# A change to a kernel

A Trainium2 kernel in raw Bass. Each change is traced through the code before it is run; then its result is given, and at the end why.

## The inputs

From the reference program:

~~~python
D_MODEL = 1024
BATCH = 1
SEQ = 512
DEPTH = 2
N_SUB = 3
HALF_STEP = 0.5
D_FF = 2816
CONV_WIDTH = 4
EPS = 1e-6
LRU_WIDTH = D_MODEL
LRU_HEADS = 8
LRU_BLOCK = LRU_WIDTH // LRU_HEADS
LRU_C = 8.0
SSD_WIDTH = D_MODEL
SSD_HEADDIM = 64
SSD_HEADS = SSD_WIDTH // SSD_HEADDIM
SSD_GROUPS = 2
SSD_STATE = 128
SSD_CHUNK = 128
SSD_CONV_DIM = SSD_WIDTH + 2 * SSD_GROUPS * SSD_STATE
HYB_SPLITS = (LRU_WIDTH, 2 * LRU_WIDTH, 2 * LRU_WIDTH + SSD_WIDTH, 2 * LRU_WIDTH + SSD_WIDTH + SSD_CONV_DIM)
HYB_IN = HYB_SPLITS[-1] + SSD_HEADS
HYB_OUT = LRU_WIDTH + SSD_WIDTH
MLSTM_WIDTH = 2 * D_MODEL
MLSTM_HEADS = 4
MLSTM_HEADDIM = MLSTM_WIDTH // MLSTM_HEADS
MLSTM_QKV_BLOCK = 4
MLSTM_CHUNK = 64
N_EVEN = (DEPTH + 1) // 2
N_ODD = DEPTH // 2
DEPTH_2 = 1
HEAD_DIM = 64
ATTN_GROUPS = ((128, 1), (512, 4), (2048, 16))
ATTN_HEADS_PER_GROUP = 4
ATTN_HEADS = ATTN_HEADS_PER_GROUP * len(ATTN_GROUPS)
ATTN_WIDTH = ATTN_HEADS * HEAD_DIM
ATTN_BLOCK = 128
ROPE_THETA = 500000.0
def setup_inputs(seed=0):
    out = dict(first_inputs(seed))
    for name, value in second_inputs(seed + 1).items():
        if name != "x":
            out[name + "_2"] = value
    return out
def setup_inputs(seed=0):
    import zlib
    import numpy as np
    out = dict(_drawn_inputs(seed))
    spreads = {}
    factors = {'lru_ba': 8.0,
     'lru_bx': 8.0,
     'ssd_conv_b': 2.992,
     'ssd_d': 3.202,
     'mlstm_conv_b': 3.139,
     'mlstm_norm_g': 2.741,
     'mlstm_skip': 4.074,
     'norm_mix_post_2': 3.839,
     'norm_ffn_pre_2': 3.513,
     'norm_ffn_post_2': 4.148,
     'iclr_a0_2': 5.989,
     'gn_w_2': 4.386,
     'gn_b_2': 8.0}
    for name, (base, spread) in spreads.items():
        noise = np.random.default_rng([zlib.crc32(name.encode()), seed]).standard_normal(out[name].shape)
        drawn = base * np.exp(spread * noise) if base else spread * noise
        out[name] = __import__('jax').numpy.asarray(drawn.astype(out[name].dtype))
    for name, factor in factors.items():
        out[name] = (out[name] * factor).astype(out[name].dtype)
    return out
~~~

## The kernel

This version passes the check below. Parts that the changes do not touch are left out, as marked.

~~~python
from contextlib import ExitStack, contextmanager, nullcontext
import numpy as np
import concourse.bass as bass
from concourse import mybir
F32 = mybir.dt.float32
F32R = mybir.dt.float32r
I32 = mybir.dt.int32
ALU = mybir.AluOpType
ACT = mybir.ActivationFunctionType
AX_X = mybir.AxisListType.X
P = 128
S = 512
# ... lines 13 to 32 left out
ML_H = 4
MLC = 2 * D // P
HC = MLC // ML_H
# ... lines 36 to 61 left out
        self.sem, self.base = sem, 0
# ... lines 63 to 76 left out
    K.stage_sems = []
# ... lines 78 to 82 left out
    K.stage_sems = None
def open_block(K):
    K.block_scope = K.nc.Block()
    K.block = K.block_scope.__enter__()
def close_block(K):
    K.block_scope.__exit__(None, None, None)
    K.block = None
    if K.retired:
        retire(K, K.retired)
        K.retired = []
# ... lines 93 to 96 left out
def setup(nc, ctx, dram):
    K = Core()
    K.nc, K.dram, K.ctx = nc, dram, ctx
    K.top = [nc.sbuf_base]
# ... lines 101 to 104 left out
        K.top[0] = (K.top[0] + 31) // 32 * 32
# ... lines 106 to 108 left out
    K.at, K.sb = at, sb
    K.stage_sems, K.block, K.retired = None, None, []
    def sem(name):
        if K.stage_sems is None:
            return ctx.enter_context(nc.semaphore(name))
        K.stage_sems.append(nc.alloc_semaphore(name=name))
        return K.stage_sems[-1]
    K.sem = sem
    K.count = lambda name: Count(K.sem(name))
    K.cols_at, ncols = column_map()
    K.x = sb("residual", [P, DC, S])
    K.h_at = (K.top[0] + 31) // 32 * 32
    K.h_hi = sb("h_hi", [P, DC, S], F32R)
    K.h_lo_at = (K.top[0] + 31) // 32 * 32
    K.h_lo = sb("h_lo", [P, DC, S], F32R)
    K.w_raw_at = (K.top[0] + 31) // 32 * 32
    K.w_raw = sb("w_raw", [P, RING, KB_MAX * P])
    K.w_hi_at = (K.top[0] + 31) // 32 * 32
    K.w_hi = sb("w_hi", [P, SPLIT, KB_MAX * P], F32R)
    K.w_lo_at = (K.top[0] + 31) // 32 * 32
    K.w_lo = sb("w_lo", [P, SPLIT, KB_MAX * P], F32R)
    K.cols = sb("cols", [P, ncols])
    K.consts = sb("consts", [P, NCONST])
    K.mods = sb("mods", [P, 192])
    K.gain = sb("gain", [P, DC])
    K.coef = sb("coef", [P, DC])
    K.c_act = sb("c_act", [P, 16])
    K.c_turn = sb("c_turn", [P, ADA_TURNS * DC])
    K.arena = (K.top[0] + 31) // 32 * 32
    K.ident = K.consts[:, 0:P]
    K.ones = K.consts[:, P:2 * P]
    K.causal = K.consts[:, 2 * P:3 * P]
    K.ps = [nc.alloc_psum_tensor(f"bank{i}", [P, S], F32) for i in range(8)]
    K.w_loaded = [K.sem(f"w_loaded{i}") for i in range(RING)]
    K.hi_done = K.count("w_hi_done")
    K.lo_done = K.count("w_lo_done")
    K.tile_mm = K.count("tile_mm")
    K.bank_free = K.count("bank_free")
    K.ada_loaded, K.ada_base = [K.sem(f"ada_loaded{i}") for i in range(2)], 0
    K.ada_step, K.ada_mm, K.ada_out = K.count("ada_step"), K.count("ada_mm"), K.count("ada_out")
    K.sq_done, K.sq_added = K.count("sq_done"), K.count("sq_added")
    K.rms_sum, K.rms_step, K.rms_root, K.rms_row = (K.count("rms_" + n) for n in ("sum", "step", "root", "row"))
    K.scaled, K.h_hi_done, K.h_ready, K.x_written = (K.count(n) for n in ("h_scaled", "h_hi_done", "h_ready", "x_written"))
    K.rs, K.pad4 = sb("rms_rs", [P, NT]), sb("rms_pad", [P, NT])
    K.final_small = [sb(n, [P, NT]) for n in ("final_r", "final_both")]
    K.t = at("h_scaled", [P, DC, S], F32, K.h_lo_at)
    K.arena = (K.top[0] + 31) // 32 * 32
    K.coef_done = K.count("coef_done")
    K.silu_done, K.gu_hi_done, K.gu_lo_done = K.count("silu_done"), K.count("gu_hi_done"), K.count("gu_lo_done")
    K.tile0 = 0
# ... lines 159 to 161 left out
def col(K, name, i=0, n=1):
    a, _ = K.cols_at[name]
    return K.cols[:, a + i:a + i + n]
def load_tile(K, sp, w, kb, t, slot, value):
    if value is not None:
        sp.wait_ge(K.lo_done.sem, value)
    sp.dma_start(K.w_raw[:, slot, 0:kb * P], w[bass.ds(t, 1)].rearrange("o p n -> p (o n)")).then_inc(K.w_loaded[slot], 16)
def split_hi(K, act, kb, slot, half, g):
    act.wait_ge(K.w_loaded[slot], 16 * (g // RING + 1) if isinstance(g, int) else (g + (RING - slot)) * (16 // RING))
    act.wait_ge(K.tile_mm.sem, g + PRIMED - 1)
    K.nc.scalar.activation(K.w_hi[:, half, 0:kb * P], K.w_raw[:, slot, 0:kb * P], ACT.Copy).then_inc(K.hi_done.sem, 1)
def split_lo(K, dve, kb, slot, half, g):
    dve.wait_ge(K.hi_done.sem, g + PRIMED + 1)
    K.nc.vector.tensor_tensor(K.w_lo[:, half, 0:kb * P], K.w_raw[:, slot, 0:kb * P],
                              K.w_hi[:, half, 0:kb * P].bitcast(F32), ALU.subtract).then_inc(K.lo_done.sem, 1)
# ... lines 177 to 187 left out
def gemm(K, w, kb, n_tiles, nxt, mm, pe_wait, act_evac=None, dve_evac=None, turn=4, post=None, side=None, head=None, squares=None, fetched=RING, fetch=RING, aside=None, slots_free=None, dve_first=None):
# ... lines 189 to 193 left out
    with one_block(K) as block:
        @block.sync
        def _(sp):
# ... lines 197 to 206 left out
            def body(i, last):
                for j in range(turn):
# ... lines 209 to 211 left out
                    elif nxt is not None and j - turn + RING < fetch:
# ... lines 213 to 219 left out
        def _(act):
            if head:
                head.act(act, lambda: split_hi(K, act, kb, 1 % RING, 1 % SPLIT, g0 + 1))
            def body(i, last):
                for j in range(turn):
# ... lines 225 to 230 left out
                    elif nxt is not None:
# ... lines 232 to 238 left out
        def _(dve):
# ... lines 240 to 243 left out
            def body(i, last):
                for j in range(turn):
# ... lines 246 to 251 left out
                    elif nxt is not None:
# ... lines 253 to 259 left out
        def _(pe):
            if head:
                head.pe(pe)
            def weights(j, k):
                return K.w_hi[:, j % SPLIT, k * P:(k + 1) * P], K.w_lo[:, j % SPLIT, k * P:(k + 1) * P]
# ... lines 265 to 325 left out
    for c in (K.hi_done, K.lo_done, K.tile_mm):
# ... lines 327 to 331 left out
        self.K, self.group, self.turn = K, group, 0
# ... lines 333 to 349 left out
        K, v = self.K, self.K.nc.vector
# ... lines 351 to 372 left out
        K = self.K
# ... lines 374 to 379 left out
        K = self.K
# ... lines 381 to 385 left out
def first_block(K, first):
# ... lines 387 to 398 left out
    K.sq_added.base = PRIMED
    with nc.Block() as block:
# ... lines 401 to 412 left out
        def _(act):
            act.wait_ge(loaded, 32)
            nc.scalar.activation(K.c_act[:], K.cols[:, K.cols_at["c"][0]:K.cols_at["c"][0] + 16], ACT.Silu).then_inc(silu_done, 1)
            nc.scalar.activation(tiny[:, 4:5], K.consts[:, 0:1], ACT.Copy).then_inc(K.hi_done.sem, PRIMED)
            act.wait_ge(K.tile_mm.sem, PRIMED)
            split_hi(K, act, first[1], 0, 0, 0)
            act.wait_ge(x_loaded, 16)
            for c in range(DC):
                squares.by_act(act, K.x[:, c:c + 1, :], c, c % 2)
        @block.gpsimd
        def _(pool):
            nc.gpsimd.memset(tiny[:, 7:8], 0.0).then_inc(K.sq_added.sem, PRIMED)
            squares.clear(pool)
            for c in range(DC - 1):
                squares.add(pool, c, c % 2)
        @block.vector
        def _(dve):
            v = nc.vector
            v.memset(tiny[:, 0:1], 0.0).then_inc(K.lo_done.sem, PRIMED)
            v.memset(tiny[:, 1:2], 0.0).then_inc(K.tile_mm.sem, PRIMED)
            v.memset(tiny[:, 2:3], 0.0).then_inc(K.bank_free.sem, PRIMED)
            v.memset(tiny[:, 3:4], 0.0).then_inc(K.ada_out.sem, 1)
            for n, c in enumerate((K.prod_done, K.conv_step)):
                v.memset(tiny[:, 5 + n:6 + n], 0.0).then_inc(c.sem, 2 * PRIMED)
            dve.wait_ge(silu_done, 1)
            own = ADA_FIRST - (ADA_GROUPS - ADA_TURNS)
            turns = K.c_turn[:].rearrange("p (t k) -> p t k", k=DC)
            v.tensor_copy(turns[:, 0:own, :], K.c_act[:, None, 0:DC].to_broadcast([P, own, DC]))
            v.tensor_copy(turns[:, own:, :], K.c_act[:, None, DC:2 * DC].to_broadcast([P, ADA_TURNS - own, DC]))
            link = Chain(dve, step)
            for n, g in enumerate(range(ADA_UP_FRONT)):
                dve.wait_ge(ada_loaded[n], 16)
                for k in range(2 * ADA_TILES):
                    block_k = ada[n][:, k // 2, (k % 2) * S:(k % 2 + 1) * S]
                    if k == 0:
                        link(v.tensor_scalar(acc[:, n], block_k, K.c_act[:, k:k + 1], None, ALU.mult))
                    else:
                        link(v.scalar_tensor_tensor(acc[:, n], block_k, K.c_act[:, k:k + 1], acc[:, n], ALU.mult, ALU.add))
            split_lo(K, dve, first[1], 0, 0, 0)
            dve.wait_ge(reduced, n_up)
            for n, g in enumerate(range(ADA_UP_FRONT)):
                a = K.cols_at["ada_b"][0] + 4 * g
                v.tensor_tensor(K.mods[:, 4 * g:4 * g + 4], mod_ps[:, 4 * n:4 * n + 4], K.cols[:, a:a + 4], ALU.add).then_inc(out, 1)
            dve.wait_ge(out, n_up)
        @block.tensor
        def _(pe):
            pe.wait_ge(loaded, 32)
            for n in range(n_up):
                pe.wait_ge(step.sem, 2 * ADA_TILES * (n + 1))
                for m in range(4):
                    last = nc.tensor.matmul(mod_ps[:, 4 * n + m:4 * n + m + 1], acc[:, n, m * P:(m + 1) * P],
                                            K.ones[:, 0:1], start=True, stop=True)
                last.then_inc(reduced, 1)
    for c in (K.hi_done, K.lo_done, K.tile_mm, K.bank_free):
        c.base = PRIMED
    K.ada_out.base = 1
    squares.advance()
    for c in (K.prod_done, K.conv_step):
        c.base = 2 * PRIMED
class Squares:
    def __init__(self, K, name, base, per=2, gain=None):
        self.K, self.per = K, per
        self.gain = K.cols_at[gain][0] if gain else None
        self.n = 2 if gain else 1
        self.sq = [K.at(f"sq_{name}{n}", [P, 2, S], F32, base + 3 * n * S * 4) for n in range(self.n)]
        self.acc = [K.at(f"sq_acc_{name}{n}", [P, S], F32, base + (3 * n + 2) * S * 4) for n in range(self.n)]
    def clear(self, pool):
        for acc in self.acc:
            self.K.nc.gpsimd.memset(acc[:], 0.0).then_inc(self.K.sq_added.sem, 1)
    def by_act(self, act, src, o, slot):
        A = self.K.nc.scalar.activation
        act.wait_ge(self.K.sq_added.sem, self.K.sq_added(self.n * o))
        A(self.sq[0][:, slot:slot + 1, :], src, ACT.Square).then_inc(self.K.sq_done.sem, 1)
        if self.gain is not None:
            A(self.sq[1][:, slot:slot + 1, :], src, ACT.Square, scale=self.K.cols[:, bass.ds(self.gain + o, 1)]).then_inc(self.K.sq_done.sem, 1)
    def by_dve(self, dve, src, o, slot):
        dve.wait_ge(self.K.sq_added.sem, self.K.sq_added(o))
        self.K.nc.vector.tensor_tensor(self.sq[0][:, slot:slot + 1, :], src, src, ALU.mult).then_inc(self.K.sq_done.sem, 1)
    def add(self, pool, o, slot):
        K = self.K
        for n in range(self.n):
            pool.wait_ge(K.sq_done.sem, K.sq_done(self.n * o + n + 1))
            pool.wait_ge(K.sq_added.sem, K.sq_added(self.n * o + n + 1))
            K.nc.gpsimd.tensor_tensor(self.acc[n][:], self.acc[n][:], self.sq[n][:, slot, :], ALU.add).then_inc(K.sq_added.sem, 1)
    def advance(self):
        self.K.sq_done.base += DC * self.n
# ... lines 499 to 507 stand in the diff
        pe.wait_ge(K.sq_added.sem, K.sq_added(0))
        for n, (acc, _) in enumerate(self.parts):
# ... lines 510 to 525 stand in the diff
        K.nc.scalar.activation(K.rs[:], K.ps[self.SUM][:, 0:NT], ACT.Sqrt, bias=col(K, "eps"), scale=1.0 / D).then_inc(K.rms_root.sem, 1)
    def rms_dve(self, dve):
        K, v = self.K, self.K.nc.vector
        dve.wait_ge(K.rms_root.sem, K.rms_root(1))
        v.reciprocal(K.rs[:], K.rs[:]).then_inc(K.rms_step.sem, 1)
    def rms_advance(self):
        K = self.K
        for c in (K.rms_sum, K.rms_step, K.rms_root, K.rms_row):
            c.base += 1
class Modulated(Rms):
    def __init__(self, K, gain, scale, shift):
        super().__init__(K)
        self.gain, self.scale, self.shift = gain, scale, shift
    def pe(self, pe):
        self.rms_pe(pe)
    def act(self, act, second_weights):
        K = self.K
        self.rms_act(act)
        second_weights()
        for c in range(DC):
            act.wait_ge(K.scaled.sem, K.scaled(c + 1))
            K.nc.scalar.activation(K.h_hi[:, c, :], K.t[:, c, :], ACT.Identity, bias=self.shift[:, c:c + 1]).then_inc(K.h_hi_done.sem, 1)
    def dve(self, dve, second_weights):
        K, v = self.K, self.K.nc.vector
        dve.wait_ge(K.bank_free.sem, K.bank_free(0))
        if K.x_written.base:
            dve.wait_ge(K.x_written.sem, K.x_written(0))
        v.scalar_tensor_tensor(K.gain[:], self.scale, 1.0, self.gain, ALU.add, ALU.mult).then_inc(K.x_written.sem, 1)
        self.rms_dve(dve)
        second_weights()
        dve.wait_ge(K.x_written.sem, K.x_written(1))
        dve.wait_ge(K.rms_row.sem, K.rms_row(1))
        for c in range(DC):
            v.scalar_tensor_tensor(K.t[:, c, :], K.x[:, c, :], K.gain[:, c:c + 1], K.ps[self.ROW][:], ALU.mult, ALU.mult).then_inc(K.scaled.sem, 1)
        for c in range(DC):
            dve.wait_ge(K.h_hi_done.sem, K.h_hi_done(c + 1))
            v.scalar_tensor_tensor(K.h_lo[:, c, :], K.t[:, c, :], self.shift[:, c:c + 1], K.h_hi[:, c, :].bitcast(F32),
                                   ALU.add, ALU.subtract).then_inc(K.h_ready.sem, 1)
    def advance(self):
        self.rms_advance()
        self.K.x_written.base += 1
# ... lines 567 to 573 stand in the diff
        self.own_root, self.own_r, self.own_row, self.own_copied, self.own_scaled = (K.sem(f"final_{n}") for n in ("root", "r", "row", "row_copied", "scaled"))
        self.r, self.both = K.final_small
    def pe(self, pe):
        K, mm = self.K, self.K.nc.tensor.matmul
        self.rms_pe(pe)
        for t in range(NT):
            last = mm(K.ps[self.OWN][:, t * P:(t + 1) * P], self.r[:, t:t + 1].to_broadcast([P, P]), K.ident, start=True, stop=True)
        last.then_inc(self.own_row, 1)
    def rms_act(self, act):
        K, A = self.K, self.K.nc.scalar.activation
        act.wait_ge(K.rms_sum.sem, K.rms_sum(1))
        A(self.r[:], K.ps[self.SUM][:, 0:NT], ACT.Sqrt, bias=col(K, "eps"), scale=1.0 / D).then_inc(self.own_root, 1)
        act.wait_ge(self.own_r, 3)
        A(K.rs[:], self.both[:], ACT.Sqrt, bias=col(K, "eps"), scale=1.0 / D).then_inc(K.rms_root.sem, 1)
    def rms_dve(self, dve):
        K, v = self.K, self.K.nc.vector
        dve.wait_ge(K.x_written.sem, K.x_written(1))
        v.tensor_tensor(K.gain[:], K.gain[:], self.final, ALU.mult).then_inc(K.x_written.sem, 1)
        dve.wait_ge(self.own_root, 1)
        v.reciprocal(self.r[:], self.r[:]).then_inc(self.own_r, 1)
        dve.wait_ge(self.own_r, 1)
        v.tensor_tensor(self.both[:], self.r[:], K.ps[self.SUM][:, NT:2 * NT], ALU.mult).then_inc(self.own_r, 1)
        dve.wait_ge(self.own_r, 2)
        v.tensor_tensor(self.both[:], self.both[:], self.r[:], ALU.mult).then_inc(self.own_r, 1)
        dve.wait_ge(K.rms_root.sem, K.rms_root(1))
        v.reciprocal(K.rs[:], K.rs[:]).then_inc(self.own_r, 1)
        dve.wait_ge(self.own_r, 4)
        v.tensor_tensor(K.rs[:], K.rs[:], self.r[:], ALU.mult).then_inc(K.rms_step.sem, 1)
        dve.wait_ge(K.x_written.sem, K.x_written(2))
    def act(self, act, second_weights):
        super().act(act, second_weights)
        act.wait_ge(self.own_row, 1)
        self.K.nc.scalar.activation(self.row[:], self.K.ps[self.OWN][:], ACT.Copy).then_inc(self.own_copied, 1)
    def loads(self, sp):
        pass
    def loads_last(self, sp):
        pass
    def pe_last(self, pe):
        pass
    def act_last(self, act):
        pass
    def pool(self, pool):
        K = self.K
        pool.wait_ge(self.own_copied, 1)
        pool.wait_ge(K.scaled.sem, K.scaled(DC))
        for c in range(DC):
            K.nc.gpsimd.tensor_tensor(K.x[:, c, :], K.x[:, c, :], self.row[:], ALU.mult).then_inc(self.own_scaled, 1)
            pool.wait_ge(self.own_scaled, c + 1)
            K.nc.gpsimd.tensor_scalar(K.x[:, c, :], K.x[:, c, :], self.final[:, c:c + 1], None, ALU.mult)
    def advance(self):
        super().advance()
        self.K.x_written.base += 1
def norm(K, name, src, gain, gate, squares=None, store=None):
    nc = K.nc
    rms = Rms(K)
    t = K.t
    with one_block(K) as block:
        @block.tensor
        def _(pe):
            rms.rms_pe(pe)
        @block.scalar
        def _(act):
            rms.rms_act(act)
            if squares:
                for c in range(DC):
                    act.wait_ge(K.x_written.sem, K.x_written(c + 2))
                    squares.by_act(act, K.x[:, c:c + 1, :], c, c % 2)
        if squares:
            @block.gpsimd
            def _(pool):
                pool.wait_ge(K.rms_row.sem, K.rms_row(1))
                squares.clear(pool)
                for c in range(DC - 1):
                    squares.add(pool, c, c % 2)
        if store:
            @block.sync
            def _(sp):
                for c in range(DC):
                    sp.wait_ge(K.x_written.sem, K.x_written(c + 2))
                    sp.dma_start(K.dram["out"][:, c, :], K.x[:, c, :]).then_inc(store, 16)
                sp.wait_ge(store, 16 * DC)
        @block.vector
        def _(dve):
            v = nc.vector
            v.tensor_tensor(K.gain[:], gain, gate, ALU.mult).then_inc(K.x_written.sem, 1)
            rms.rms_dve(dve)
            dve.wait_ge(K.rms_row.sem, K.rms_row(1))
            dve.wait_ge(K.x_written.sem, K.x_written(1))
            for c in range(DC):
                v.scalar_tensor_tensor(t[:, c, :], src[:, c, :], K.gain[:, c:c + 1], K.ps[rms.ROW][:], ALU.mult, ALU.mult).then_inc(K.scaled.sem, 1)
                dve.wait_ge(K.scaled.sem, K.scaled(c + 1))
                v.tensor_tensor(K.x[:, c, :], K.x[:, c, :], t[:, c, :], ALU.add).then_inc(K.x_written.sem, 1)
    rms.rms_advance()
    K.x_written.base += DC + 1
    K.scaled.base += DC
    if squares:
        squares.advance()
def swiglu(K, name, w_gu, w_down, nxt, head, gate, ada=None, double=False):
    nc = K.nc
    sil_done, guhi_done = K.silu_done, K.gu_hi_done
    gu_hi = K.at(f"{name}_gu_hi", [P, FC, S], F32R, K.arena)
    gu_lo = K.at(f"{name}_gu_lo", [P, FC, S], F32R, K.arena + FC * S * 4)
    sil = K.at(f"{name}_sil_t", [P, 2, S], F32, K.arena + 2 * FC * S * 4)
    prod = K.at(f"{name}_prod_t", [P, 2, S], F32, K.arena + 2 * FC * S * 4 + 2 * S * 4)
    side = Modulation(K, ada, K.arena + 2 * FC * S * 4 + 4 * S * 4) if ada else None
    done = K.prod_done
    def mm(k, j):
        return K.h_hi[:, k, :], K.h_lo[:, k, :], j, k == 0, k == DC - 1
    def pe_wait(pe, i, j, t):
        if j % 2 == 0:
            pe.wait_ge(done.sem, done(2 * i + j // 2 - 1))
    def act_evac(act, i, j, t, mm_done):
        f = 2 * i + j // 2
        if j % 2 == 0:
            act.wait_ge(K.tile_mm.sem, mm_done)
            act.wait_ge(done.sem, done(f - 1))
            nc.scalar.activation(sil[:, j // 2, :], K.ps[j][:], ACT.Silu).then_inc(sil_done.sem, 1)
        else:
            act.wait_ge(done.sem, done(f + 1))
            nc.scalar.activation(gu_hi[:, bass.ds(f, 1), :], prod[:, j // 2:j // 2 + 1, :], ACT.Copy).then_inc(guhi_done.sem, 1)
    def dve_evac(dve, i, j, t, mm_done):
        f = 2 * i + j // 2
        if j % 2 == 1:
            dve.wait_ge(K.tile_mm.sem, mm_done)
            dve.wait_ge(sil_done.sem, sil_done(f + 1))
            nc.vector.tensor_tensor(prod[:, j // 2, :], sil[:, j // 2, :], K.ps[j][:], ALU.mult).then_inc(done.sem, 1)
            dve.wait_ge(guhi_done.sem, guhi_done(f + 1))
            nc.vector.tensor_tensor(gu_lo[:, bass.ds(f, 1), :], prod[:, j // 2:j // 2 + 1, :],
                                    gu_hi[:, bass.ds(f, 1), :].bitcast(F32), ALU.subtract).then_inc(K.gu_lo_done.sem, 1)
    gemm(K, w_gu, DC, 2 * FC, (w_down, KB_MAX), mm, pe_wait, act_evac, dve_evac, side=side, head=head)
    low = K.gu_lo_done(0)
    for c in (done, sil_done, guhi_done, K.gu_lo_done):
        c.base += FC
    def mm2(k, j):
        kc = (j % 2) * KB_MAX + k
        return gu_hi[:, kc, :], gu_lo[:, kc, :], j // 2, kc == 0, kc == FC - 1
    project(K, w_down, KB_MAX, 2, mm2, nxt, gate, 0.5, Squares(K, name, K.h_at, gain="final_g" if double else None), side=side,
            ready=lambda pe, j: pe.wait_ge(K.gu_lo_done.sem, low + FC - 1 + j % 2))
def root_table(K, act):
    K.nc.scalar.activation(K.pad4[:], K.consts[:, 0:NT], ACT.Sqrt)
def project(K, w, kb, tpo, mm, nxt, gate, half, squares, turn=4, side=None, ready=None):
# ... lines 715 to 742 left out
def conv_evacs(K, raw, dst, dst0, o0, weights, bias, n_all, ring=True, lead=CONV - 1):
# ... lines 744 to 769 left out
def stream_out(K, w, n, nxt, act_evac, dve_evac=None, post=None, head=None, squares=None, fetched=RING, fetch=RING, aside=None, slots_free=None, ready=None, bank0=0):
# ... lines 771 to 777 left out
    gemm(K, w, DC, n, nxt, mm, pe_wait, act_evac, dve_evac, post=post, head=head, squares=squares,
         fetched=fetched, fetch=fetch, aside=aside, slots_free=slots_free)
# ... lines 780 to 1045 left out
    ps = [[K.ps[4 * g + n] for n in range(4)] for g in range(SSD_G)]
# ... lines 1047 to 1142 left out
def hybrid_out(K, proj, GATE, nxt, gate):
# ... lines 1144 to 1150 left out
    sq_done, sum_done, r_done, root_done, v_done, hi_done = (K.sem(f"hyb_{k}") for k in ("sq", "sum", "r", "root", "v", "hi"))
# ... lines 1152 to 1154 left out
    with one_block(K) as block:
        @block.scalar
        def _(act):
            for g in range(SSD_G):
                nc.scalar.activation(sq[:, per * g:per * (g + 1), :], proj[:, GATE + DC + per * g:GATE + DC + per * (g + 1), :], ACT.Square).then_inc(sq_done, 1)
            with act.Fori(0, DC) as c:
                nc.scalar.activation(hi[:, bass.ds(c, 1), :], proj[:, bass.ds(GATE + c, 1), :], ACT.Copy).then_inc(hi_done, 1)
# ... lines 1162 to 1164 left out
            with act.Fori(0, DC) as c:
                act.wait_ge(v_done, c + 1)
                nc.scalar.activation(hi[:, bass.ds(DC + c, 1), :], proj[:, bass.ds(GATE + DC + c, 1), :], ACT.Copy).then_inc(hi_done, 1)
# ... lines 1168 to 1170 left out
        def _(pool):
            with pool.Fori(0, DC) as c:
                pool.wait_ge(hi_done, c + 1)
# ... lines 1174 to 1182 left out
        def _(dve):
# ... lines 1184 to 1194 left out
            with dve.Fori(DC, 2 * DC) as c:
                dve.wait_ge(hi_done, c + 1)
# ... lines 1197 to 1206 left out
def mlstm(K, nxt, head, gate):
# ... lines 1208 to 1253 left out
    y_done, hi_done, lo_done = K.count("ml_y"), K.sem("ml_hi_done"), K.sem("ml_lo_done")
    free = K.bank_free
    def act_evac(act, i, j, t, mm_done):
# ... lines 1257 to 1259 left out
        nc.scalar.activation(hi[:, bass.ds(t, 1), :], xm[:, bass.ds(t, 1), ML_LEAD:], ACT.Copy).then_inc(hi_done, 1)
    def dve_evac(dve, i, j, t, mm_done):
# ... lines 1262 to 1264 left out
        dve.wait_ge(hi_done, t + 1)
# ... lines 1266 to 1278 left out
        self.K, self.M, self.silu = K, M, silu
# ... lines 1280 to 1305 left out
        K, M = self.K, self.M
# ... lines 1307 to 1311 left out
        K, M = self.K, self.M
# ... lines 1313 to 1317 left out
def ml_heads(K, M):
# ... lines 1319 to 1354 left out
    with one_block(K) as block:
        @block.tensor
        def _(pe):
# ... lines 1358 to 1399 left out
            def scores(h, parts):
                after(pe, "v", 4 * h + 4)
                for sb in parts:
# ... lines 1403 to 1412 left out
            def sums(h):
# ... lines 1414 to 1416 left out
                for t in range(NT):
                    parts = range(1) if h + 1 < ML_H else range(HC)
                    for c in parts:
                        if h + 1 == ML_H:
                            after(pe, "sq", 4 * h + c + 1)
                        last = mm(RB[:, t:t + 1], sq[:, c, tok(t)], K.ones[:, 0:1], start=c == 0, stop=c == parts[-1])
# ... lines 1423 to 1525 left out
        def _(dve):
# ... lines 1527 to 1567 left out
            def weighted(h, parts):
                for sb in parts:
# ... lines 1570 to 1629 left out
def second_block(K):
# ... lines 1631 to 1655 left out
        stream_out(K, d[w], n_tiles, (d[nxt], DC), ae, de, head=head if n == 0 else None, aside=head if n == 0 else None,
                   fetched=RING if n == 0 else RWKV_FETCH, fetch=RWKV_FETCH)
# ... lines 1658 to 1681 left out
    free, merged, hi_done, lo_done = K.bank_free, K.count("merged"), K.sem("merged_hi"), K.sem("merged_lo")
# ... lines 1683 to 1689 left out
    def act_evac(act, i, j, t, mm_done):
        act.wait_ge(merged.sem, 2 * t + 2)
        nc.scalar.activation(K.h_hi[:, bass.ds(t, 1), :], gates[:, bass.ds(t, 1), :], ACT.Copy).then_inc(hi_done, 1)
    def dve_evac(dve, i, j, t, mm_done):
# ... lines 1694 to 1700 left out
        dve.wait_ge(hi_done, t + 1)
# ... lines 1702 to 1762 left out
    norm(K, "n2f", f, col(K, "ffn_post", 0, 8), gate=gt2, store=K.stored)
# ... lines 1764 to 1780 left out
def attention(K, p1, o_hi, o_lo, base):
# ... lines 1782 to 1947 left out
    order2, ln_done, tr_done, e_done, bc_done, fin, hi_done = (K.count("atw_order"), *(K.sem("atw_" + n) for n in ("ln", "tr", "e", "bc", "fin", "hi")))
    with nc.Block() as block:
        @block.scalar
        def _(act):
# ... lines 1952 to 1954 left out
            for c in range(2):
                act.wait_ge(fin, c + 1)
                nc.scalar.activation(o_hi[:, c, :], o[:, 0, c, :], ACT.Copy).then_inc(hi_done, 1)
# ... lines 1958 to 1969 left out
        def _(dve):
# ... lines 1971 to 1997 left out
            for c in range(2):
                dve.wait_ge(hi_done, c + 1)
# ... lines 2000 to 2641 left out
        K = setup(nc, ctx, dram)
        K.prod_done = K.count("prod_done")
        K.conv_step = K.count("conv_step")
# ... lines 2645 to 2650 left out
        K.stored = K.sem("out_stored")
# ... lines 2652 to 2785 left out
~~~

## The check

Each version is built for the chip and then run in the instruction-level simulator with its race detector on. The run must end, and the outputs must be finite and agree with the reference within bounds. A version can fail by a data race, a semaphore race, a deadlock, NaN or inf, wrong values, a read of memory that it has not written, or a refusal by the build. The simulator fills memory that was never written with NaN and refuses most reads of bytes that still belong to an earlier tile.

## Change 1, to the kernel above

~~~diff
--- before.py
+++ after.py
@@ -499,9 +499,13 @@
         self.K.sq_added.base += DC * self.n
         self.K.sq_parts = [(acc, sq[:, 1, :]) for acc, sq in zip(self.acc, self.sq)]
 class Rms:
-    SUM, ROW = 4, 5
+    SUM, ROW, IDLE = 4, 5, 6
     def __init__(self, K):
         self.K, self.parts = K, K.sq_parts
+    def keep_busy(self, n):
+        w = self.K.w_hi[:, 0, :]
+        for _ in range(n):
+            self.K.nc.tensor.matmul(self.K.ps[self.IDLE][:], w[:, 0:P], w[:, 0:S], start=True, stop=True)
     def rms_pe(self, pe):
         K, mm = self.K, self.K.nc.tensor.matmul
         total = K.ps[self.SUM]
@@ -510,16 +514,20 @@
             for t in range(NT):
                 a = n * NT + t
                 mm(total[:, a:a + 1], acc[:, t * P:(t + 1) * P], K.ones[:, 0:1], start=a == 0, stop=False, skip_group_check=True)
+        pe.wait_ge(K.hi_done.sem, K.hi_done(1))
+        self.keep_busy(3)
         pe.wait_ge(K.sq_done.sem, K.sq_done(0))
         for n, (_, end) in enumerate(self.parts):
             for t in range(NT):
                 a = n * NT + t
                 last = mm(total[:, a:a + 1], end[:, t * P:(t + 1) * P], K.ones[:, 0:1], start=False, stop=True, skip_group_check=True)
         last.then_inc(K.rms_sum.sem, 1)
+        self.keep_busy(4)
         pe.wait_ge(K.rms_step.sem, K.rms_step(1))
         for t in range(NT):
             last = mm(K.ps[self.ROW][:, t * P:(t + 1) * P], K.rs[:, t:t + 1].to_broadcast([P, P]), K.ident, start=True, stop=True)
         last.then_inc(K.rms_row.sem, 1)
+        self.keep_busy(8)
     def rms_act(self, act):
         K = self.K
         act.wait_ge(K.rms_sum.sem, K.rms_sum(1))
@@ -567,7 +575,7 @@
         for c in (self.K.scaled, self.K.h_hi_done, self.K.h_ready):
             c.base += DC
 class FinalModulated(Modulated):
-    OWN = 6
+    OWN, IDLE = 6, 3
     def __init__(self, K, gain, scale, shift, final, row):
         super().__init__(K, gain, scale, shift)
         self.final, self.row = final, row
~~~

### Trace

1. The hunks in order.
- `Rms` gains `IDLE = 6` and `keep_busy(n)`: n matmuls, stationary `w_hi[:, 0, 0:P]`, moving `w_hi[:, 0, 0:S]`, output all of bank `IDLE`, `start=True, stop=True`, no semaphore increment.
- `rms_pe` gains `pe.wait_ge(K.hi_done.sem, K.hi_done(1))` and three idle matmuls before the `sq_done` wait, four after `rms_sum`, and eight after `rms_row`.
- `FinalModulated` keeps `OWN = 6` and takes `IDLE = 3`.

2. Operand legality. `w_hi` is `[P, SPLIT, KB_MAX * P]` in F32R. Swiglu covers FC chunks with two halves of `KB_MAX`; FC is 2816/128 = 22, so `KB_MAX` is 11 and a row has 1408 columns. The stationary is 128 columns and the moving operand 512. The output is `[128, 512]` fp32, 2048 bytes, exactly one bank. Both operands are F32R in SBUF. This is legal.

3. Are columns 0..511 of half 0 written? A tile with kb = DC = 8 writes 1024 columns, and a down tile writes 1408. In `first_block`, `split_hi(K, act, first[1], 0, 0, 0)` fills half 0 and raises `hi_done` from PRIMED to PRIMED+1, after which the base is PRIMED. The first head's wait for `hi_done(1)` is therefore met by the split that wrote those bytes.

4. Can half 0 be overwritten under the idle reads? The head's second split goes to half `1 % SPLIT` as tile g0+1. A split for a later tile g waits `K.tile_mm.sem, g + PRIMED - 1`, so tile g-1 must be finished. For g0+2 that means tile g0+1's matmuls are done, and these stand behind all idle matmuls on PE. The Trainium skill's TensorE page states that matmuls start and complete in program order. With SPLIT at least 2, that closes the overwrite.

5. Do the idle matmuls disturb the sums? SUM is bank 4, ROW is bank 5, idle output is bank 6. `first_mm` clears written-bits only in its own bank and quadrants, as the PSUM page says. The open group in bank 4 between the `acc` and `end` matmuls keeps its bits. With `FinalModulated`, `OWN` is bank 6 while idle goes to bank 3, so the row copied by ScalarE is not overwritten.

6. Does another engine touch the idle bank meanwhile? In swiglu, bank 3 is read by DVE only after tile j=3's `tile_mm`, which PE issues after the head. In `norm`, the printed engines read banks 4 and 5. The side modulation's bank, and the evacuations before a norm where `one_block` shares a block, are in lines left out, so bank 6 there stays undecided.

7. Is `hi_done(1)` reached at every call of `rms_pe`? `gemm` moves the bases of `hi_done`, `lo_done` and `tile_mm` at its end. With n tiles from base B, the splits of its own tiles bring the count to B+n, and the base becomes B+n. The extra increment to B+n+1 comes only from the first tile of the following weights, under `elif nxt is not None:`. With a following GEMM, a norm's `hi_done(1)` is met: for B=100 and n=8, the count is 109 and the wait is for 109.

8. The last norm. `norm(K, "n2f", f, ..., gate=gt2, store=K.stored)` writes `out`; no weights follow it in the computation. The three `nxt is not None` branches exist for a GEMM with nothing after it. Its call is in lines left out, but the printed norm that stores the output is its natural successor. Then the count is B+n, say 108, and PE waits for 109.

9. Does anything inside that norm raise `hi_done`? Its scalar function is `rms.rms_act(act)` and, only with `squares`, `by_act`. Neither calls `split_hi`. ScalarE waits for `rms_sum(1)`, which PE would signal after the blocked wait. DVE waits for `rms_root(1)`, then would feed `rms_step`. SP waits for `x_written`. None of these engines can advance `hi_done`, so all of them stay blocked.

10. Are the heads exposed to the same cycle? `Modulated.act` runs `rms_act` before `second_weights()`, so a head needing tile 1's split would hang. The wait asks only for one increment, already made in the preceding stage, so the heads pass.

11. Weighing. The strongest finding is the final norm, where `hi_done(1)` names a split of a next tile that does not exist. It is certain on every schedule once the last GEMM has no successor. Possible bank 6 sharing in unseen lines is weaker. The forecast is a hang at the last norm's new wait.

Verdict before the run: it deadlocks (chance of passing: 12 in 100).

### Result

The version deadlocked.

~~~text
DeadlockException: Deadlock detected!
simulate(): machine quiescent with 44 timeline(s) still parked — deadlock:
  core 0 I-25698: parked on SemWait { wait: SyncWait { sync_type: semaphore, id: 104, ant_name: Some("w_hi_done"), wait_mode: sem_ge_imm, wait_value: Some(485), wait_reg: None }, receive_overhead_ns: 29 }
  core 0 I-25726: parked on SemWait { wait: SyncWait { sync_type: semaphore, id: 115, ant_name: Some("rms_sum"), wait_mode: sem_ge_imm, wait_value: Some(10), wait_reg: None }, receive_overhead_ns: 8 }
  core 0 I-25730: parked on SemWait { wait: SyncWait { sync_type: semaphore, id: 122, ant_name: Some("x_written"), wait_mode: sem_ge
~~~

## Trying a fix

Steps 8 and 9 found this. In the message `w_hi_done` waits for 485, so the base is 484 and no split of a next tile raises it. ScalarE's parked `rms_sum` wait for 10 is behind it. The third entry, on `x_written`, is cut before its value. That the tenth use is `n2f` is likely.

~~~diff
--- before.py
+++ after.py
@@ -502,5 +502,5 @@
     SUM, ROW, IDLE = 4, 5, 6
     def __init__(self, K):
-        self.K, self.parts = K, K.sq_parts
+        self.K, self.parts, self.ahead = K, K.sq_parts, 1
     def keep_busy(self, n):
         w = self.K.w_hi[:, 0, :]
@@ -515,5 +515,5 @@
                 a = n * NT + t
                 mm(total[:, a:a + 1], acc[:, t * P:(t + 1) * P], K.ones[:, 0:1], start=a == 0, stop=False, skip_group_check=True)
-        pe.wait_ge(K.hi_done.sem, K.hi_done(1))
+        pe.wait_ge(K.hi_done.sem, K.hi_done(self.ahead))
         self.keep_busy(3)
         pe.wait_ge(K.sq_done.sem, K.sq_done(0))
@@ -635,4 +635,5 @@
     nc = K.nc
     rms = Rms(K)
+    rms.ahead = 0 if store else 1
     t = K.t
     with one_block(K) as block:
~~~

The norm with `store` waits for `hi_done(0)`, the splits of the finished GEMM, and no later split writes half 0 under its idle reads. Every other use keeps `hi_done(1)`, which protects the read of the next tile's split. All idle matmuls stay. The open risk is a PSUM bank: bank 6, or bank 3 in `FinalModulated`, may still be read by an evacuation or the side modulation in left-out lines, and a race on bank 6 in the norm that hung could have been hidden by the deadlock. Chance of passing: 77 in 100.

The patched version passed the check.

The run confirms the cause and the cure: with `rms.ahead` at 0 only where `store` is given, that norm ends, though this was not tried on a chip. All idle matmuls stay and no overlap is given up. That the tenth use is `n2f` was a guess at left-out lines; the pass supports it, since the wait changed nowhere else. The forecast's doubt about banks 6 and 3 is settled for the simulator only.

## Why change 1 failed

The rule comes from the code: a wait is met only if an increment already made or still to run reaches its value, and `hi_done(1)` names a split that exists only where weights follow. The unchanged kernel had no such wait, so PE reached the `rms_sum` increment in the last norm too. A chip would hang as well, because no instruction there raises `w_hi_done` any further.

The trace in hindsight. The forecast was right, and steps 8 and 9 decided it. Step 4 is false: "so tile g-1 must be finished". `tile_mm` starts at PRIMED, so the value `g + PRIMED - 1` means g-1 tiles are done, the last being tile g-2. The split for g0+2 thus waits for g0, not "tile g0+1". The conclusion holds, since g0's matmuls also stand behind the idle ones on PE. Steps 7 and 8 rested on left-out lines: that the preceding GEMM gets no `nxt`, and where the extra split is issued. The result supports both. The doubt of step 6 about bank 6 is settled for the simulator only: the patched version keeps those matmuls in both norms and in the heads.

To carry over. When a wait on the next stage's first increment is added to a routine shared by many calls, check each call that has no next stage to make that increment, the last call above all.
